# A change to a kernel

A Trainium2 kernel in raw Bass for eight cores. Each change is traced through the code before it is run; then its result is given, and at the end why.

## The inputs

From the reference program:

~~~python
D_MODEL = 1024
BATCH = 1
SEQ = 1024
DEPTH = 1
CHUNK = 64
MEM_LEN = 256
Q_BLOCK = 128
FOX_HEADS = 8
FOX_HEAD_DIM = 64
FOX_WIDTH = FOX_HEADS * FOX_HEAD_DIM
FORGET_BIAS = 2.0
SSM_GROUP = 16
SSM_WIDTH = 512
SSM_GROUPS = SSM_WIDTH // SSM_GROUP
SSM_STATE = 64
DT_MIN = 1e-3
DT_MAX = 1e-1
CA_HEADS = 8
CA_HEAD_DIM = 64
CA_WIDTH = CA_HEADS * CA_HEAD_DIM
CA_LEFT_CHUNKS = 8
CA_BAND = (CA_LEFT_CHUNKS + 1) * CHUNK
REL_MIN = -(CHUNK - 1)
REL_MAX = 4 * CHUNK
N_REL = REL_MAX - REL_MIN + 1
N_BRANCH = 3
XA_HEADS = 4
XA_HEAD_DIM = D_MODEL // XA_HEADS
D_FF = 2816
CONV_WIDTH = 3
DN_ALPHA = (2 * DEPTH) ** 0.25
DN_BETA = (8 * DEPTH) ** -0.25
LN_EPS = 1e-5
NEG_INF = -1e30
_SPLITS = (FOX_WIDTH, FOX_WIDTH, FOX_WIDTH, FOX_HEADS, SSM_WIDTH,
           CA_WIDTH, CA_WIDTH, CA_WIDTH, D_MODEL, D_MODEL, D_MODEL)
N_IN = sum(_SPLITS)
kernel_name = "hybrid_fox_s5_chunkattn_deepnorm"
~~~

The reference program's inputs, by name, type and shape, before any split over the cores:

~~~text
x: float32 [1, 1024, 1024]
mem: float32 [1, 256, 1024]
w_in: float32 [1, 1024, 6664]
b_in: float32 [1, 6664]
ssm_lambda_re: float32 [1, 32, 64]
ssm_lambda_im: float32 [1, 32, 64]
ssm_log_dt: float32 [1, 32]
ssm_b_re: float32 [1, 32, 64, 16]
ssm_b_im: float32 [1, 32, 64, 16]
ssm_c_re: float32 [1, 32, 16, 64]
ssm_c_im: float32 [1, 32, 16, 64]
ssm_d: float32 [1, 512]
ca_rel_bias: float32 [1, 8, 320]
w_fox_o: float32 [1, 512, 1024]
w_ssm_glu: float32 [1, 512, 2048]
w_ca_o: float32 [1, 512, 1024]
w_o: float32 [1, 1024, 1024]
xa_wq: float32 [1, 1024, 1024]
xa_wkv: float32 [1, 1024, 2048]
xa_wo: float32 [1, 1024, 1024]
ffn_w_up: float32 [1, 1024, 5632]
ffn_conv_w: float32 [1, 3, 2816]
ffn_conv_b: float32 [1, 2816]
ffn_w_down: float32 [1, 2816, 1024]
ln_g: float32 [1, 3, 1024]
ln_b: float32 [1, 3, 1024]
~~~

## The kernel

This version passes the check below. Parts that the changes do not touch are left out, as marked.

~~~python
from contextlib import ExitStack
import concourse.bass as bass
from concourse import mybir
F32 = mybir.dt.float32
F32R = mybir.dt.float32r
BF16 = mybir.dt.bfloat16
ALU = mybir.AluOpType
ACT = mybir.ActivationFunctionType
AXX = mybir.AxisListType.X
CORES = 8
P = 128
D = 1024
S = 1024
KD = D // P
# ... lines 15 to 17 left out
PAIRS = HEADS // 2
QN = S // CORES
HALO = 2
# ... lines 21 to 48 left out
STAGES = (("su", 2), ("fk", 2), ("fv", 2), ("ck", 2), ("cv", 2), ("fq", 2), ("cq", 2), ("gs", 4),
          ("glu", 4), ("gate", 8), ("foxo", 2), ("cao", 2), ("km", 4), ("wo", 4), ("vm", 3), ("xq", 4),
# ... lines 51 to 67 left out
                      for j in range(_count)]
PAIR0 = {}
for _m, (_name, _j, _) in enumerate(PAIR_LIST):
    PAIR0.setdefault(_name, _m)
PAIR_PIECE = {m: pcs for m, (_, _, pcs) in enumerate(PAIR_LIST)}
STAGE_PAIRS = {n: [m for m, (s, _, _) in enumerate(PAIR_LIST) if s == n] for n, _ in STAGES[5:]}
SLOT_END = {q // 2: m for m, pcs in PAIR_PIECE.items() for q in pcs}
def ring_place(q):
    return q % RING
UNSCALED = 2
EXTRA_HOMES = ((7, PAIR0["cao"]), (8, PAIR0["km"] - 1), (9, PAIR0["km"] - 1), (10, PAIR0["km"] - 1), (11, PAIR0["km"] - 1),
               (12, PAIR0["vl"]), (13, PAIR0["xo"]))
def homes():
    place, gate = {n: n % RAW_A for n in range(NA)}, {}
    free = [(-1, b) for b in range(7)] + sorted((m, b) for b, m in EXTRA_HOMES)
    for n in range(NA, N_SLOTS):
        gate[n], place[n] = free.pop(0)
        free = sorted(free + [(SLOT_END[n], place[n])])
    return place, gate
HOME, HOME_GATE = homes()
def pair_bank(m):
    name, j, _ = PAIR_LIST[m]
    if name == "vl":
        return 2
    if name in ("gs", "glu", "gate", "foxo", "cao"):
        return (2, 4, 5)[m % 3]
    if name in ("up", "down"):
        return 4 + (m - PAIR0["up"]) % 4
    return 4 + m % 2
PAIR_BANK = [pair_bank(m) for m in range(len(PAIR_LIST))]
PAIR_BEFORE = [max((k for k in range(m) if PAIR_BANK[k] == PAIR_BANK[m]), default=None)
               for m in range(len(PAIR_LIST))]
RAW_KB = (64.5, 72.5, 80.5, 96.5, 88.5, 104.5, 0, 8, 175.75, 189, 133.5, 141.5, 197, 16)
MEM_PAIRS = STAGE_PAIRS["km"] + STAGE_PAIRS["vm"] + STAGE_PAIRS["vl"]
MEM_SLOT = {m: PAIR_PIECE[m][0] // 2 for m in MEM_PAIRS}
MEM_SPLIT_STEP = PAIRS + 1
DOWN_PIECES = [q for m in STAGE_PAIRS["down"] for q in PAIR_PIECE[m]]
WD_RING, WD_AHEAD, WD_FROM = 8, 8, 16
piece_tiles = lambda d: 2 if d % 6 == 5 else 4
ACT_EMPTIES = ("fq", "cq", "gs", "gate", "km", "vm", "vl", "xq")
# ... lines 108 to 114 stand in the diff
OUTER = 7
FFM, FFT = 32, 256
OWN0, U1 = NPB, NPB + 4
SU_BLOCKS = len(BLOCKS)
for _s in range(2):
    BLOCKS += [(SLOT0["fk"] + _s, "fk", 2 * _s + f, c) for f in range(2) for c in range(2)]
for _s in range(2):
    BLOCKS += [(SLOT0["fv"] + _s, "fv", _s, b) for b in range(8)]
for _s in range(2):
    BLOCKS += [(SLOT0["ck"] + _s, "ck", 2 * _s + f, c) for f in range(2) for c in range(2)]
for _s in range(2):
    BLOCKS += [(SLOT0["cv"] + _s, "cv", _s, b) for b in range(6)]
FIRST = {}
for _j, (_s, _, _, _) in enumerate(BLOCKS):
    FIRST.setdefault(_s, _j)
N_BLOCKS = len(BLOCKS)
SPLIT_AFTER = {FIRST.get(_s + 1, N_BLOCKS) - 1: _s for _s in range(1, NA)}
SPLIT_AFTER[U1 + 2] = 0
def block_bank(j):
    if j < OUTER:
        return j if j < OUTER - 1 else 7
    return (j - OUTER) % 4 if j < SU_BLOCKS else j % 3
def bank_before(j):
    return max((i for i in range(j) if block_bank(i) == block_bank(j)), default=None)
SCAN_LAG = 3
HH_TILES, XRES_TILES, MBH_TILES, MBT_TILES = 2, 6, 10, 14
SCAN_BANK, SCAN_RING = 3, 4
assert KD * OWN <= 4 * 2 * VN
TABLE_GROUPS = ST // 2
TURN_AFTER = {FIRST[SLOT0["fk"] + 1] + _h: range(4 * _h, 4 * _h + 4) for _h in range(2)}
G_AFTER = {}
for _t, _b in enumerate([1, 1, 2, 2, 3, 3] + [4, 4, 5, 6, 7, 8, 9, 10, 10, 11]):
    G_AFTER.setdefault(FIRST[SLOT0["fk"] + 1] + _b, []).append(_t)
assert FIRST[SLOT0["fv"]] == FIRST[SLOT0["fk"] + 1] + 4
SCAN_AFTER = {FIRST[SLOT0["fv"] + 1] + 4 + 5 * k // 4: k for k in range(ST + SCAN_LAG)}
TWO_LAG = 2
TWO_AFTER = {FIRST[SLOT0["fv"] + 1] + 4 + 5 * n // 2: n for n in range(ST // 2 + TWO_LAG)}
UNITS = [("fox", -1)] + [("fox", h) for h in range(HEADS)] + [("ca", -1)] + [("ca", h) for h in range(HEADS)]
N_UNITS = len(UNITS)
STEPS = [[0]] + [[2 * i + 1, 2 * i + 2] for i in range(PAIRS)]
# ... lines 155 to 183 left out
def hybrid_layer(nc, xT, x_own, memT, w_slots, w_ff, b_ff, b_cols, su_bias, valid_u, valid_k, fox_halo_mask,
                 ca_mask, ca_halo_mask, halo_on, g_row, b_row, back_count, lam_re, lam_im, log_dt, b_re, b_im, c_re, c_im,
                 ssm_d, rel, rel_halo, conv, ln_cols, cum_scratch, out):
    with ExitStack() as ctx:
        sem = lambda name: ctx.enter_context(nc.semaphore(name))
# ... lines 189 to 210 left out
        IDN, ONES = at("IDN", 184, P), at("ONES", 184.5, P)
# ... lines 212 to 230 left out
        RAWS = [at(f"RAW{b}", kb, 2048) for b, kb in enumerate(RAW_KB)]
        SB = at("SB", 16, 2 * S)
        MB = [at(f"MB{b}", kb, S) for b, kb in enumerate((24, 28, 8, 12))]
# ... lines 234 to 236 left out
        HT = at("HT", 48.3125, 2 * P)
# ... lines 238 to 258 left out
        WDH = [at(f"WDH{b}", kb, PC, F32R) for b, kb in enumerate((35.5, 39.5, 52, 57, 165.5, 171.75, 125, 129.25))]
# ... lines 260 to 266 left out
        PS = ctx.enter_context(nc.psum_tensor("PS", [P, 8 * HALF], F32))
        bank = lambda b: PS[:, b * HALF:(b + 1) * HALF]
# ... lines 269 to 296 left out
        pair_done, pr_act, pr_dve = sem("pair_done"), sem("pair_emptied_by_act"), sem("pair_emptied_by_dve")
# ... lines 298 to 315 left out
        s_ready, s_sum, nmax, exp_done, rsum, p_ready = (sem("att_" + n) for n in (
            "scores", "summed", "nmax", "exp", "rsum", "p_ready"))
# ... lines 318 to 325 left out
        lns = [{n: sem(f"ln{k}_{n}") for n in ("mean", "centred", "squared", "var", "veps", "sqrt", "rstd",
                                               "normed0", "normed", "scaled0",
                                               "scaled", "masked")} for k in range(2)]
        ln3 = {n: sem("ln3_" + n) for n in ("params", "turned", "copied", "stats", "step", "sqrt",
                                              "scaled", "shifted")}
        xa = {n: sem("xa_" + n) for n in ("s", "max", "nmax", "exp", "rsum", "p", "t", "copied",
# ... lines 332 to 353 left out
        def emptied(m):
            return (pr_act if PAIR_LIST[m][0] in ACT_EMPTIES else pr_dve), emptied_count(m)
        def wait_banks(eng, m):
            if PAIR_BEFORE[m] is not None:
                eng.wait_ge(*emptied(PAIR_BEFORE[m]))
# ... lines 359 to 361 left out
        def act_mem_split(act):
            act.wait_ge(mem_loaded, 16)
            act.wait_ge(pv, HEADS)
            for h in range(2):
                c = slice(h * 4 * MEM, (h + 1) * 4 * MEM)
                act.activation(MH[:, c], MRAW[:, c], ACT.Copy).then_inc(mem_hi, 1)
        def dve_mem_split(dve):
            for h in range(2):
                c = slice(h * 4 * MEM, (h + 1) * 4 * MEM)
                dve.wait_ge(mem_hi, h + 1)
                dve.tensor_tensor(ML[:, c], MRAW[:, c], MH[:, c].bitcast(F32), ALU.subtract).then_inc(mem_lo, 1)
        def act_kv_split(act, i):
            n = MEM_SLOT[MEM_PAIRS[i]]
            act.wait_ge(raw[HOME[n]], 16 * loads_before(n))
            if i >= 2:
                act.wait_ge(pair_done, MEM_PAIRS[i - 2] + 1)
            else:
                act.wait_ge(pv, 2 * HEADS)
            for h in range(2):
                c = slice(h * PC, (h + 1) * PC)
                act.activation(WKH[i % 2][:, c], RAWS[HOME[n]][:, c], ACT.Copy).then_inc(mem_hi, 1)
        def dve_kv_split(dve, i):
            n = MEM_SLOT[MEM_PAIRS[i]]
            for h in range(2):
                c = slice(h * PC, (h + 1) * PC)
                dve.wait_ge(mem_hi, 2 + 2 * i + h + 1)
                dve.tensor_tensor(WKL[HOME[n]][:, c], RAWS[HOME[n]][:, c], WKH[i % 2][:, c].bitcast(F32),
                                  ALU.subtract).then_inc(mem_lo, 1)
        def wait_pair(eng, m):
            eng.wait_ge(pair_done, m + 1)
        def pe_pair(pe, m, x, ready=None):
            dst = pair_out(m)
            nk = x.shape[1]
            wait_banks(pe, m)
            wait_loaded(pe, m)
            for f in range(2):
                for k in range(nk):
                    if ready and f == 0 and k % 4 == 0:
                        pe.wait_ge(*ready(k // 4))
                    w = raw_piece(PAIR_PIECE[m][k // 4])
                    c0 = k % 4 * 256 + f * P
                    t = slice(HALO if f and PAIR_LIST[m][0] == "up" else 0, OWN)
                    mm = pe.matmul(dst[:, f, t], w[:, c0:c0 + P], x[:, k, t], start=(k == 0), stop=(k == nk - 1))
            mm.then_inc(pair_done, 1)
        def pe_unscaled_pair(pe, m):
            dst = pair_out(m, OWN + 1)
            wait_banks(pe, m)
            wait_loaded(pe, m)
# ... lines 410 to 416 stand in the diff
            mm.then_inc(pair_done, 1)
        def pe_su_bias(pe, j):
            _, _, a, b = BLOCKS[j]
            for part in (SUBH, SUBL):
                mm = pe.matmul(bank(block_bank(j))[:, 0:256], VROWR[:, P * b:P * b + P],
                               part[:, 256 * a:256 * a + 256], start=False, stop=(part is SUBL))
            mm.then_inc(blk_done, 1)
        def pe_first(pe):
            pe.wait_ge(wff_clear, 1)
            for _ in range(12):
                pe.matmul(bank(7)[:, 0:P], ONES[:, :], ONES[:, :], start=True, stop=True)
            for k in range(KD):
                for x_, w_, done in ((xh, wh, x_hi), (xh, wl, w0_lo), (xl, wh, x_lo)):
                    pe.wait_ge(done, k + 1)
                    for b in range(OUTER):
                        pe.matmul(bank(block_bank(b))[:, 0:256], x_[:, k, P * b:P * b + P], w0_slice(w_, k),
                                  start=(k == 0 and x_ is xh and w_ is wh), stop=False)
            pe.wait_ge(sub_hi, 2)
            pe.wait_ge(sub_lo, 1)
            for j in range(OUTER):
                pe_su_bias(pe, j)
            pe.wait_ge(wff_ready, 1)
            pe.wait_ge(xraw[KD - 1], 32)
            for k in range(KD):
                for c in range(S // FFT):
                    x0 = k * NX + K0 + FFT * c
                    mm = pe.matmul(bank(6)[FFM * c:FFM * c + FFM, 0:FFT], wf[:, k, :], XRAW[:, x0:x0 + FFT],
                                   start=(k == 0), stop=(k == KD - 1))
            mm.then_inc(ff_done, 1)
        def pe_own(pe, j):
            s, _, a, _ = BLOCKS[j]
            if j == OWN0 + 2:
                pe.wait_ge(raw[HOME[1]], 16)
            pe.wait_ge(blk_free, bank_before(j) + 1)
            for k in range(KD):
                w = raw_piece(2 * s + k // 4)
                c0 = k % 4 * 256 + a % 2 * P
                mm = pe.matmul(bank(block_bank(j))[:, 0:OWN], w[:, c0:c0 + P],
                               XRAW[:, k * NX + PRIOR:(k + 1) * NX], start=(k == 0), stop=(k == KD - 1))
            mm.then_inc(blk_done, 1)
        def pe_block(pe, j):
# ... lines 458 to 463 left out
            for k in range(KD):
                q, kk = 2 * s + k // 4, k % 4
                if kind in ("u", "fv", "cv"):
                    p0 = {"u": P * b, "fv": K0 + P * b, "cv": CA0 + (64 + P * (b - 1) if b else 0)}[kind]
                    w = slice(kk * 256, kk * 256 + 256)
# ... lines 469 to 472 left out
                else:
                    p0, n = {"fk": (K0 + HALF * b, HALF),
                             "ck": (CA0 + CK_CHUNK * b, CK_CHUNK)}[kind]
                    w = slice(kk * 256 + a % 2 * P, kk * 256 + a % 2 * P + P)
                    for i, (w_, x_) in enumerate(((wh, xh), (wh, xl), (wl, xh))):
# ... lines 478 to 483 left out
        def act_block(act, j):
            s, kind, a, b = BLOCKS[j]
            src = bank(block_bank(j))
            act.wait_ge(blk_done, j + 1)
            if kind in ("u", "fv", "cv"):
                dst = {"u": utok, "fv": vf, "cv": vc}[kind][:, b, 256 * a:256 * a + 256]
                act.activation(dst, src[:, 0:256], ACT.Copy).then_inc(blk_free, 1)
            else:
# ... lines 492 to 496 left out
                act.activation(dst, src[:, 0:n], ACT.Identity, bias=BC[:, c:c + 1],
# ... lines 498 to 510 left out
        def dve_prior(dve, t):
            g = bank(4 + t % 2)[:, 0:32 * NPB].rearrange("p (n c) -> p n c", c=16)
            b = lambda c: BBC[:, c * 256 + 16 * t:c * 256 + 16 * t + 16].unsqueeze(1).to_broadcast(
# ... lines 514 to 529 left out
        def pe_scan_in(pe, n):
# ... lines 531 to 534 left out
            for m in range(2):
                for k in (2 * n, 2 * n + 1):
                    i, tau = divmod(k, 4)
                    r = slice(32 * tau, 32 * tau + 32)
# ... lines 539 to 542 left out
        def pe_scan_out(pe, n):
# ... lines 544 to 547 left out
            for m in range(2):
                for k in (2 * n, 2 * n + 1):
                    r = slice(32 * (k % 4), 32 * (k % 4) + 32)
# ... lines 551 to 554 left out
        def dve_scan(dve, k):
# ... lines 556 to 566 left out
            if 0 <= k - 1 < ST:
# ... lines 568 to 572 left out
                decay = SP[:, 6 * ST + j:6 * ST + j + 1].to_broadcast([P, OWN])
# ... lines 574 to 618 left out
        def pe_scores(pe, step):
# ... lines 620 to 627 left out
            if h < 0:
                pe.wait_ge(qbd_ready, 1 if kind == "fox" else 2)
                for c in range(0, n, HALF):
                    w = min(HALF, n - c)
                    for p in range(PAIRS):
                        g = slice(HW * p, HW * p + HW)
# ... lines 634 to 638 left out
            for c in range(0, n, HALF):
                w = min(HALF, n - c)
                last = c + w == n
                for u in units:
                    r = slice(HD * (UNITS[u][1] % 2), HD * (UNITS[u][1] % 2) + HD)
# ... lines 644 to 652 left out
        def pe_turn(pe, u, g):
            if g == 0:
                pe.wait_ge(p_ready, u + 1)
            src = prob_tile(u)
            for i, (col, _) in enumerate(turns(u)[g]):
                mm = pe.transpose(turn_bank(u, g)[:, i * P:(i + 1) * P], src[:, col:col + P], IDN[:, :])
            mm.then_inc(t_ready, 1)
        def act_turn(act, u, g):
# ... lines 661 to 663 left out
            src = turn_bank(u, g)[:, 0:n * P].rearrange("p (b q) -> p b q", q=P)
            act.wait_ge(t_ready, 2 * u + g + 1)
            if h < 0:
                c0 = (0 if kind == "fox" else P) + 16 * b0
                act.activation(HT[:, c0:c0 + 16 * n].rearrange("p (b g r) -> p b g r", g=PAIRS, r=4),
                               src.rearrange("p b (g r) -> p b g r", r=HW)[:, :, :, 0:4],
                               ACT.Copy).then_inc(t_copied, 1)
            else:
# ... lines 672 to 674 left out
                act.activation(pt[:, h % 2, b0:b0 + n, HALO:OWN], src, ACT.Copy).then_inc(t_copied, 1)
        def pool_halo_cols(pool, i):
# ... lines 677 to 681 left out
            src = HT[:, c0 + 16 * b0:c0 + 16 * (b0 + n)].rearrange("p (b g q e) -> p g e b q", g=PAIRS, q=HALO, e=2)
            pool.tensor_copy(pt[:, :, 0:n, 0:HALO], src[:, i % PAIRS]).then_inc(ht_copied, 1)
        def pe_values(pe, step):
# ... lines 685 to 694 left out
            for b in range(8 if kind == "fox" else 6):
                for u in units:
                    h = UNITS[u][1]
                    hh = h % 2
                    rows, cols = slice(HD * hh, HD * hh + HD), slice(HD * h, HD * h + HD)
# ... lines 700 to 726 left out
            act.activation(dst[:, p, :], bank(3)[:, 0:OWN], ACT.Identity,
                           bias=BC[:, c:c + 1]).then_inc(o_copied, 1)
        def dve_rowmax(dve, u):
            kind, h = UNITS[u]
            n, b, c0 = unit_width(u), u % 2, score_col(u)
            if h < 0:
                dve.wait_ge(halo_ready, 1 if kind == "fox" else 2)
                bias = MBH[:, 0:n]
            else:
                v = head_index(u)
                if kind == "fox":
                    dve.wait_ge(mb_fox[v % MB_RING], 16 * (v // MB_RING + 1))
                else:
                    dve.wait_ge(ca_ready, v - HEADS + 1)
                bias = MB[v % MB_RING][:, 0:n]
                if v >= 2:
                    dve.wait_ge(t_ready, 2 * (unit_of_head(v - 2) + 1))
            dve.wait_ge(s_ready, u + 1)
            dve.tensor_tensor_reduce(prob_tile(u)[:, 0:n], PS[:, c0:c0 + n], bias, 1.0, LOWEST, ALU.add, ALU.max,
                                     MX[:, b:b + 1]).then_inc(s_sum, 1)
            dve.wait_ge(s_sum, u + 1)
            dve.tensor_scalar(MX[:, 2 + b:3 + b], MX[:, b:b + 1], -1.0, None, ALU.mult).then_inc(nmax, 1)
        def act_exp(act, u):
            n, b = unit_width(u), u % 2
            x = prob_tile(u)[:, 0:n]
            act.wait_ge(nmax, u + 1)
            act.activation(x, x, ACT.Exp, bias=MX[:, 2 + b:3 + b],
                           accum_out=MX[:, 4 + b:5 + b]).then_inc(exp_done, 1)
        def dve_normalise(dve, u):
            n, b = unit_width(u), u % 2
            x = prob_tile(u)[:, 0:n]
            dve.wait_ge(exp_done, u + 1)
            dve.reciprocal(MX[:, 6 + b:7 + b], MX[:, 4 + b:5 + b]).then_inc(rsum, 1)
            dve.wait_ge(rsum, u + 1)
            dve.tensor_scalar(x, x, MX[:, 6 + b:7 + b], None, ALU.mult).then_inc(p_ready, 1)
        def pe_sums(pe, dst, src, w, ready, done):
            for k in range(KD):
                if k % 2 == 0:
                    pe.wait_ge(*ready(k // 2))
# ... lines 766 to 776 stand in the diff
            pe_sums(pe, bank(0), x, w, ready, lns[which]["mean"])
            pe_variance(pe, which, x2, w)
# ... lines 779 to 787 stand in the diff
            t = lambda j: LNT[:, j * OWN:j * OWN + w]
            dve.wait_ge(ln["var"], 1)
            dve.tensor_scalar(t(0), bank(1)[:, 0:w], EPS[which], None, ALU.add).then_inc(ln["veps"], 1)
            dve.wait_ge(ln["sqrt"], 1)
            chain(dve.reciprocal(t(2), t(1)))
            chain(dve.tensor_tensor(t(3), t(2), t(2), ALU.mult))
            chain(dve.tensor_tensor(t(3), t(3), t(0), ALU.mult))
            chain(dve.tensor_scalar(t(3), t(3), -0.5, 1.5, ALU.mult, ALU.add))
            dve.tensor_tensor(t(2), t(2), t(3), ALU.mult).then_inc(ln["rstd"], 1)
            dve.wait_ge(ln["rstd"], 1)
            ln_normalise(dve, which, x, w, 0).then_inc(ln["normed0"], 1)
            dve.wait_ge(ln["normed0"], 1)
            for k in range(4):
                sc = dve.tensor_scalar(y[:, k, :], x[:, k, :], ln_col(which, 0, k), ln_col(which, 1, k), ALU.mult,
# ... lines 802 to 808 stand in the diff
        def ln_col(which, c, k):
            return LNC[:, (2 * which + c) * KD + k:(2 * which + c) * KD + k + 1]
        def ln_normalise(eng, which, x, w, h):
            return eng.tensor_tensor(x[:, halves_of(h), :], x[:, halves_of(h), :],
                                     LNT[:, 2 * OWN:2 * OWN + w].unsqueeze(1).to_broadcast([P, 4, w]), ALU.mult)
        def pool_ln_end(pool, which, x, w):
            pool.wait_ge(lns[which]["rstd"], 1)
            ln_normalise(pool, which, x, w, 1).then_inc(lns[which]["normed"], 1)
# ... lines 817 to 826 stand in the diff
            cp.then_inc(lns[1]["squared"], 1)
        def act_ln_sqrt(act, which, w):
            ln = lns[which]
            act.wait_ge(ln["veps"], 1)
            act.activation(LNT[:, OWN:OWN + w], LNT[:, 0:w], ACT.Sqrt).then_inc(ln["sqrt"], 1)
        def act_ln_scale(act, which, x, y, w):
            ln = lns[which]
            act.wait_ge(ln["normed"], 1)
            for k in range(4, KD):
                act.activation(y[:, k, :], x[:, k, :], ACT.Identity, bias=ln_col(which, 1, k),
                               scale=ln_col(which, 0, k)).then_inc(ln["scaled"], 1)
        def dve_ln_mask(dve):
            ln = lns[1]
            for h in range(2):
                ks = halves_of(h)
                dve.wait_ge(*((ln["scaled"], 4) if h else (ln["scaled0"], 1)))
                dve.tensor_scalar(xf[:, ks, 0:HALO], xf[:, ks, 0:HALO], DC[:, 6:7], None,
                                  ALU.mult).then_inc(ln["masked"], 1)
        ptx = v4(PTX, 2, 2, OWN)
# ... lines 846 to 852 stand in the diff
                        mm = pe.matmul(bank(X_BANK[0])[XHW * h:XHW * h + XHW, 0:MEM], qx[:, 2 * h + c2, 0:XHW],
                                       km[:, 2 * h + c2, :], start=(c2 == 0), stop=(c2 == 1))
            else:
                for c in range(2 * u - 2, 2 * u):
# ... lines 857 to 892 stand in the diff
            else:
                if u >= 3:
                    act.wait_ge(xa["pv"], u - 2)
# ... lines 896 to 902 stand in the diff
            if h == XH_HEADS - 1:
                pe.wait_ge(*emptied(PAIR0["vl"]))
            for c2 in range(2):
                f0 = (2 * h + c2) * P
                for c in range(2):
                    mm = pe.matmul(x_out(h)[:, c2, :], vm[:, c, f0:f0 + P], ptx[:, h % 2, c, :],
                                   start=(c == 0), stop=(c == 1))
            mm.then_inc(xa["pv"], 1)
        def act_x_values(act, h):
            act.wait_ge(xa["pv"], h + 1)
            act.activation(oxp[:, 2 * h:2 * h + 2, :], x_out(h), ACT.Copy).then_inc(xa["out"], 1)
        quarter = lambda t, j: t[:, j * 256:(j + 1) * 256]
        stat = lambda j: STATS[:, 24 + j:25 + j]
        def pe_turn_residual(pe):
            pe.wait_ge(lns[1]["masked"], 2)
            for k in range(KD):
                mm = pe.transpose(bank(2 + k // 4)[:, k % 4 * P:(k % 4 + 1) * P], xf[:, k, HALO:OWN], IDN[:, :])
                if k % 4 == 3:
                    mm.then_inc(ln3["turned"], 1)
        def act_residual(act):
            for h in range(2):
                act.wait_ge(ln3["turned"], h + 1)
                act.activation(XFT[:, h * HALF:(h + 1) * HALF], bank(2 + h), ACT.Copy).then_inc(ln3["copied"], 1)
        def pe_down(pe, m):
            wait_banks(pe, m)
            dst = bank(PAIR_BANK[m])[:, 0:256]
            j = m - PAIR0["down"]
            for k in range(FF_TILES):
                d = 6 * j + k // 4
                if k % 4 == 0:
                    pe.wait_ge(wd_lo, d + 1)
                if j == 0:
                    pe.wait_ge(hp_lo, k + 1)
                c0 = k % 4 * 256
                whi = WDH[d % WD_RING][:, c0:c0 + 256]
                q = PAIR_PIECE[m][k // 4]
                wlo = WDL[HOME[q // 2]][:, q % 2 * PC + c0:q % 2 * PC + c0 + 256]
                for i, (x, w) in enumerate(((HPH, whi), (HPH, wlo), (HPL, whi))):
                    mm = pe.matmul(dst, hp_tile(x, k), w, start=(k == 0 and i == 0), stop=(k == FF_TILES - 1 and i == 2))
# ... lines 942 to 947 left out
        def act_hp_split(act, k):
            act.wait_ge(*emptied(STAGE_PAIRS["up"][k]))
# ... lines 950 to 954 left out
        def act_down_split(act, d):
# ... lines 956 to 959 left out
            if d >= WD_RING:
                j, h = divmod(d - WD_RING, 6)
                if h == 5:
                    act.wait_ge(pair_done, PAIR0["down"] + j + 1)
# ... lines 964 to 974 left out
        def dve_down(dve, m):
            j = m - PAIR0["down"]
            if j == 0:
                dve.wait_ge(ln3["copied"], 2)
# ... lines 979 to 981 left out
            dve.wait_ge(*emptied(m))
# ... lines 983 to 1038 left out
        def _(pool):
# ... lines 1040 to 1043 left out
            pool.memset(IDN[:, :], 0.0)
# ... lines 1045 to 1049 left out
            pool.affine_select(out=IDN[:, :], in_=IDN[:, :], compare_op=ALU.not_equal, fill=1.0,
# ... lines 1051 to 1062 left out
            for dst, src in small:
                pool.dma_start(dst, src).then_inc(params, 16)
# ... lines 1065 to 1088 left out
            pool.memset(CAMH[:, :], 0.0).then_inc(halo_clear, 1)
            pool.wait_ge(halo_clear, 3)
            for r in range(4):
                pool.dma_start(CAMH[r:P:HW, :], halo_rows(ca_halo_mask, r)).then_inc(masks_in, 16)
            pool.memset(QBD["fox"][:, :], 0.0)
            pool.memset(QBD["ca"][:, :], 0.0).then_inc(pool_set, 1)
            pool.wait_ge(blk_done, N_BLOCKS)
            def rows(v):
                b = v % MB_RING
                if v >= MB_RING:
                    pool.wait_ge(s_sum, unit_of_head(v - MB_RING) + 1)
                if v < HEADS:
                    pool.dma_start(MB[b][:, :], cum_scratch[v:v + 1, :].partition_broadcast(P)).then_inc(mb_fox[b], 16)
                else:
                    pool.dma_start(MB[b][:, 0:CAQ], rel[v - HEADS]).then_inc(mb_ca[b], 16)
            def mask_rows(v):
                b = v % MB_RING
                pool.wait_ge(masks_in, 80)
                pool.wait_ge(mb_ca[b], 16 * ((v - HEADS) // MB_RING + 1))
                pool.tensor_tensor(MB[b][:, 0:CAQ], MB[b][:, 0:CAQ], CAM[:, :], ALU.add).then_inc(ca_ready, 1)
            for v in range(MB_RING):
                rows(v)
            for i in range(HEADS):
                pool_halo_cols(pool, i)
                for v in range(2 * i + MB_RING, min(2 * i + MB_RING + 2, 2 * HEADS)):
                    rows(v)
                if i == 0:
                    pool.wait_ge(s_sum, 1)
                    for r in range(4):
                        pool.dma_start(MBH[r:P:HW, 0:CAH], halo_rows(rel_halo, r)).then_inc(halo_in, 16)
                elif i == 1:
                    pool.wait_ge(halo_in, 192)
                    pool.wait_ge(masks_in, 80)
                    pool.tensor_tensor(MBH[:, 0:CAH], MBH[:, 0:CAH], CAMH[:, :], ALU.add).then_inc(halo_ready, 1)
                    pool.dma_start(MRAW[:, :].rearrange("p (k t) -> p k t", k=KD),
                                   memT.rearrange("k p t -> p k t")).then_inc(mem_loaded, 16)
                if HEADS <= 2 * i + 2 < 2 * HEADS:
                    pool.wait_ge(p_ready, unit_of_head(2 * i + 1) + 1)
                    for v in range(2 * i + 2, 2 * i + 4):
                        mask_rows(v)
# ... lines 1129 to 1135 stand in the diff
                pool.tensor_copy(ptx[:, h % 2, :, 0:HALO], src[:, :, h, :]).then_inc(xa["halo_cols"], 1)
            pool.wait_ge(xa["s"], XH_HEADS + 1)
            for dst, src in ((GROW, g_row), (BROW, b_row)):
                pool.dma_start(dst[:, :], src.partition_broadcast(P)).then_inc(ln3["params"], 16)
            pool_ln_end(pool, 1, rt, OWN)
        @block.scalar
        def _(act):
            act.dma_start(WFF[:, :], w_ff).then_inc(wff_loaded, 16)
            for dst, src in ((SP[:, 0:16], lam_re), (SP[:, 16:32], lam_im), (SP[:, 32:48], log_dt)):
                act.dma_start(dst, src).then_inc(rates, 16)
            act.dma_start(VROW[32:33, :], valid_u).then_inc(sub_loaded, 16)
            act.dma_start(SUB[32:33, :], su_bias).then_inc(sub_loaded, 16)
            act.wait_ge(wff_loaded, 16)
            act.wait_ge(wff_clear, 1)
            act.activation(wf[:, :, 0:8], v3(WFF, KD, 8), ACT.Copy).then_inc(wff_ready, 1)
            for k in range(KD):
                act.wait_ge(xraw[k], 32)
                act.activation(w0_slice(wh, k), w0_slice(raw_piece, k), ACT.Copy).then_inc(w0_hi, 1)
                act.activation(xh[:, k, :], XRAW[:, k * NX:(k + 1) * NX], ACT.Copy).then_inc(x_hi, 1)
                if k == 0:
                    act.wait_ge(rates, 48)
                    act.activation(spv(4), spv(2), ACT.Exp).then_inc(sa, 1)
                elif k == 1:
                    act.wait_ge(su, EXP_STEP)
                    act.activation(spv(6), spv(5), ACT.Exp).then_inc(sa, 1)
                    act.activation(spv(23), spv(5), ACT.Exp, scale=float(P)).then_inc(sa, 1)
                elif k == 4:
                    act.wait_ge(su, SIN_STEP)
                    act.activation(spv(11), spv(9), ACT.Sin)
                    act.activation(spv(12), spv(10), ACT.Sin).then_inc(sa, 1)
            act.wait_ge(sub_loaded, 32)
            act.wait_ge(bias_clear, 3)
            act.activation(SUBH[32:33, :], SUB[32:33, :], ACT.Copy).then_inc(sub_hi, 1)
            act.activation(VROWR[32:33, :], VROW[32:33, :], ACT.Copy).then_inc(sub_hi, 1)
            for q in range(2, RING):
                split_hi(act, q)
            for j in range(OWN0):
                act_block(act, j)
            act.wait_ge(params, 16 * N_SMALL)
            for j in range(OWN0, U1):
# ... lines 1176 to 1206 left out
            def after_pair(m):
                stage, j, _ = PAIR_LIST[m]
                two = slice(2 * j, 2 * j + 2)
# ... lines 1210 to 1225 left out
                elif stage == "glu":
                    if j >= 2:
                        act.wait_ge(*emptied(m - 2))
# ... lines 1229 to 1231 left out
                elif stage == "xq":
# ... lines 1233 to 1240 left out
            for step, (before, behind) in enumerate(FILL):
# ... lines 1242 to 1256 left out
            for i, m in enumerate(STAGE_PAIRS["km"]):
                after_pair(m)
                act_kv_split(act, i + 2)
            for j, m in enumerate(STAGE_PAIRS["vm"]):
# ... lines 1261 to 1268 left out
            for m in STAGE_PAIRS["xq"]:
                after_pair(m)
            for u in range(XH_HEADS + 1):
                act_x_exp(act, u)
            for u in range(XH_HEADS + 1):
                act_x_turn(act, u)
                if u >= 2:
                    act_x_values(act, u - 2)
                if u == 2:
                    after_pair(PAIR0["vl"])
            act_x_values(act, XH_HEADS - 1)
            act.wait_ge(xa["out"], XH_HEADS)
# ... lines 1281 to 1285 left out
            for i, m in enumerate(STAGE_PAIRS["up"]):
# ... lines 1287 to 1302 left out
        def _(pe):
# ... lines 1304 to 1306 left out
            for j in range(U1, N_BLOCKS):
                if j == FIRST[SLOT0["fk"]]:
# ... lines 1309 to 1311 left out
                    for c in range(2):
                        for i in range(4):
                            t, q = divmod(4 * c + i, 2)
                            mm = pe.transpose(bank(6 + c)[:, i * P:(i + 1) * P],
                                              BP[:, q * 512 + t * P:q * 512 + (t + 1) * P], IDN[:, :])
                        mm.then_inc(bt_turned, 1)
                pe_block(pe, j)
                for n in TURN_AFTER.get(j, ()):
# ... lines 1320 to 1325 left out
                    for i in range(4):
                        mm = pe.transpose(bank(4 + n % 4)[:, i * P:(i + 1) * P],
                                          TT_[:, (4 * g + i) * P:(4 * g + i + 1) * P], IDN[:, :])
# ... lines 1329 to 1356 left out
            pe.wait_ge(*emptied(PAIR0["cq"] + 1))
            for step, (before, behind) in enumerate(FILL):
                for u in STEPS[step]:
                    pe_turn(pe, u, 0)
                    pe_turn(pe, u, 1)
                for m in before:
                    filler(m)
                if step + 1 < len(STEPS):
                    pe_scores(pe, step + 1)
                pe_values(pe, step)
                for m in behind:
                    filler(m)
            for m in STAGE_PAIRS["cao"]:
                filler(m)
            mh, ml = v3(MH, KD, MEM), v3(ML, KD, MEM)
            def memory_pair(m):
                dst = pair_out(m, 256)
                i = MEM_PAIRS.index(m)
                whi, wlo = WKH[i % 2], WKL[HOME[MEM_SLOT[m]]]
                wait_banks(pe, m)
                for f in range(2):
                    fs = slice(f * P, (f + 1) * P)
                    for k in range(KD):
                        if f == 0 and k % 4 == 0:
                            pe.wait_ge(mem_lo, 2 + 2 * i + k // 4 + 1)
                        ks = slice(k * 256, (k + 1) * 256)
                        for t, (w, x) in enumerate(((whi, mh), (whi, ml), (wlo, mh))):
                            a, b = ((w[:, ks][:, fs], x[:, k, :]) if PAIR_LIST[m][0] == "km"
                                    else (x[:, k, fs], w[:, ks]))
                            mm = pe.matmul(dst[:, f, :], a, b, start=(k == 0 and t == 0), stop=(k == KD - 1 and t == 2))
                mm.then_inc(pair_done, 1)
            pe.wait_ge(mem_lo, 2)
            for m in STAGE_PAIRS["km"]:
                memory_pair(m)
            for m in STAGE_PAIRS["wo"]:
                pe_pair(pe, m, mgd, lambda i: (merged, 2 * i + 2))
            for j, m in enumerate(STAGE_PAIRS["vm"]):
                memory_pair(m)
                if j == 0:
                    pe_sums(pe, bank(0), rt, OWN, lambda i: emptied(PAIR0["wo"] + i), lns[0]["mean"])
                elif j == 1:
# ... lines 1398 to 1404 stand in the diff
            for u in range(XH_HEADS + 1):
                pe_x_turn(pe, u)
                if u >= 2:
                    pe_x_values(pe, u - 2)
            pe_x_values(pe, XH_HEADS - 1)
            for m in STAGE_PAIRS["xo"]:
                pe_pair(pe, m, oxp, lambda i: (xa["out"], 2 * i + 2))
            pe_ln(pe, 1, rt, sq, OWN, lambda i: emptied(PAIR0["xo"] + i))
            for i, m in enumerate(STAGE_PAIRS["up"]):
                if i == 2:
                    pe_turn_residual(pe)
                if i < UNSCALED:
                    pe_unscaled_pair(pe, m)
                else:
                    pe_pair(pe, m, xf, lambda i: (lns[1]["masked"], i + 1))
            for m in STAGE_PAIRS["down"]:
                pe_down(pe, m)
        @block.vector
        def _(dve):
            count = {"su": 0, "dv": 0}
            def link(ins):
                count["su"] += 1
                ins.then_inc(su, 1)
                dve.wait_ge(su, count["su"])
            def chain(ins):
                count["dv"] += 1
                ins.then_inc(dv, 1)
                dve.wait_ge(dv, count["dv"])
            v = spv
            E = lambda c, m: PRM[:, :].rearrange("p (t n) -> p t n", n=NPRM)[:, :, 8 * c + m]
            Eb = lambda c, m, n: PRM[:, :].rearrange("p (t n) -> p t n", n=NPRM)[
                :, :, 8 * c + m:8 * c + m + 1].to_broadcast([P, ST, n])
            TT, TS, STT = dve.tensor_tensor, dve.tensor_scalar, dve.scalar_tensor_tensor
            def rates_in():
                link(dve.memset(DC[:, 5:6], 1.0))
                dve.wait_ge(rates, 48)
                link(TS(v(3), v(0), -1e-4, None, ALU.min))
                dve.wait_ge(sa, 1)
                link(TT(v(5), v(3), v(4), ALU.mult))
# ... lines 1444 to 1527 left out
            gb = lambda a: v(a).unsqueeze(2).to_broadcast([P, 16, 16])
# ... lines 1529 to 1531 left out
            for c, (x1, x2, op) in enumerate(((br, bi, ALU.subtract), (bi, br, ALU.add))):
                TT(t3(BTMP[:, 0:256]), x2, gb(20), ALU.mult)
                link(TT(t3(BBAR[:, c * 256:(c + 1) * 256]), x1, gb(19), ALU.mult))
                link(TT(BBC[:, c * 256:(c + 1) * 256], BBAR[:, c * 256:(c + 1) * 256], BTMP[:, 0:256], op))
                for g in range(2):
                    r = slice(64 * g, 64 * g + 64)
# ... lines 1538 to 1562 left out
            def forget_sums():
# ... lines 1564 to 1566 left out
                link(dve.tensor_tensor_scan(FFE[0:8, :], DC[0:8, 5:6].to_broadcast([8, S]),
# ... lines 1568 to 1570 left out
            def start_state():
# ... lines 1572 to 1576 left out
                last = lambda c: vt[:, :, c, P - 1:P].to_broadcast([P, ST, NPB])
# ... lines 1578 to 1619 left out
            def after_pair(m):
                stage, j, _ = PAIR_LIST[m]
                two = slice(2 * j, 2 * j + 2)
# ... lines 1623 to 1629 left out
                if stage == "glu":
                    g, t = gates[:, 8 + j, :], tg[:, j % 2, 0, :]
                    dve.wait_ge(glu_sig, j + 1)
                    if j == 0:
                        dve.wait_ge(*emptied(STAGE_PAIRS["gs"][-1]))
                    STT(tg[:, j % 2, 1, :], t, 1.0, ps[:, 0, :], ALU.add, ALU.mult).then_inc(pr_dve, 1)
                    dve.wait_ge(*emptied(m))
                    chain(STT(g, g, 1.0, tg[:, j % 2, 1, :], ALU.add, ALU.mult))
                elif stage == "foxo":
                    g = gates[:, two, :]
                    if j == 0:
                        dve.wait_ge(*emptied(STAGE_PAIRS["gate"][-1]))
                    STT(g, g, 1.0, ps, ALU.add, ALU.mult).then_inc(pr_dve, 1)
                    dve.wait_ge(*emptied(m))
                    chain(STT(g, gates[:, 8 + 2 * j:10 + 2 * j, :], 0.5, g, ALU.mult, ALU.add))
                elif stage == "cao":
                    g = gates[:, 16 + 2 * j:18 + 2 * j, :]
                    STT(g, g, 1.0, ps, ALU.add, ALU.mult).then_inc(pr_dve, 1)
                    dve.wait_ge(*emptied(m))
# ... lines 1649 to 1653 left out
            def halo_queries(kind, q):
                dve.wait_ge(*emptied(PAIR0["fq" if kind == "fox" else "cq"] + 1))
                for h in range(HEADS):
                    p, hh = divmod(h, 2)
                    r = slice(HD * hh, HD * hh + HD)
# ... lines 1659 to 1666 left out
            for step, (before, behind) in enumerate(FILL):
# ... lines 1668 to 1678 left out
            for m in STAGE_PAIRS["cao"]:
                after_pair(m)
                if m - PAIR0["cao"] in (0, 3):
                    dve_kv_split(dve, (m - PAIR0["cao"]) // 3)
# ... lines 1683 to 1686 left out
            for j, m in enumerate(STAGE_PAIRS["vm"]):
# ... lines 1688 to 1694 left out
            for m in STAGE_PAIRS["xq"]:
                after_pair(m)
            for u in range(XH_HEADS + 1):
                dve_x_max(dve, u)
            for u in range(XH_HEADS + 1):
                dve_x_normalise(dve, u)
# ... lines 1701 to 1708 left out
            for i, m in enumerate(STAGE_PAIRS["up"]):
# ... lines 1710 to 1714 left out
                if i < UNSCALED:
# ... lines 1716 to 1719 left out
                    dve.tensor_copy(shift.unsqueeze(2), ps[:, :, OWN:OWN + 1])
# ... lines 1721 to 1747 left out
            for j, m in enumerate(STAGE_PAIRS["down"]):
# ... lines 1749 to 1752 left out
def kernel(**inputs):
# ... lines 1754 to 1770 left out
    mats = {"foxo": g["w_fox_o"][0], "cao": g["w_ca_o"][0], "wo": g["w_o"][0], "km": kv[:, :D], "vm": kv[:, D:], "vl": kv[:, D + 3 * 256:],
            "xq": g["xa_wq"][0], "xo": g["xa_wo"][0], **{n: w for n, (w, _) in part.items()}}
# ... lines 1773 to 1841 left out
~~~

## The check

Each version is built for the chip and then run in the instruction-level simulator with its race detector on. The run must end, and the outputs must be finite and agree with the reference within bounds. A version can fail by a data race, a semaphore race, a deadlock, NaN or inf, wrong values, a read of memory that it has not written, or a refusal by the build. The simulator fills memory that was never written with NaN and refuses most reads of bytes that still belong to an earlier tile.

## Change 1, to the kernel above

~~~diff
--- before.py
+++ after.py
@@ -108,7 +108,8 @@
 def emptied_count(m):
     act = PAIR_LIST[m][0] in ACT_EMPTIES
     return sum((PAIR_LIST[k][0] in ACT_EMPTIES) == act for k in range(m + 1))
-X_BANK, XT_BANK, XV_BANK = (0, 1, 4, 5, 6), (7, 6), (0, 1)
+X_ORDER = (1, 2, 0, 3, 4)
+X_BANK, XT_BANK, XV_BANK = (0, 1, 3, 4, 5), (7, 6), (0, 1)
 CK_CHUNK = CAK // 2
 BLOCKS = [(0, "u", 0, b) for b in range(NPB)] + [(f // 2, "o", f, 0) for f in range(4)]
 BLOCKS += [(1, "u", 1, b) for b in range(NPB)]
@@ -410,7 +411,7 @@
             for f in range(2):
                 for k in range(KD):
                     if f == 0 and k % 4 == 0:
-                        pe.wait_ge(*((lns[1]["squared"] if k else lns[1]["centred"]), 3))
+                        pe.wait_ge(*((lns[1]["squared"] if k else lns[1]["centred"]), 5))
                     w = raw_piece(PAIR_PIECE[m][k // 4])
                     c0 = k % 4 * 256 + f * P
                     mm = pe.matmul(dst[:, f, :], w[:, c0:c0 + P], cg[:, k, :], start=(k == 0), stop=(k == KD - 1))
@@ -766,11 +767,13 @@
                 mm = pe.matmul(dst[:, 0:w], ONES[:, :], src[:, k, :], start=(k == 0), stop=(k == KD - 1))
             mm.then_inc(done, 1)
         halves_of = lambda h: slice(4 * h, 4 * h + 4)
+        ln_parts = lambda which: [slice(c, c + (4, 2)[which]) for c in range(0, KD, (4, 2)[which])]
         def pe_variance(pe, which, x2, w):
             ln = lns[which]
+            n = (4, 2)[which]
             for k in range(KD):
-                if k % 4 == 0:
-                    pe.wait_ge(ln["squared"], k // 4 + 1)
+                if k % n == 0:
+                    pe.wait_ge(ln["squared"], k // n + 1)
                 mm = pe.matmul(bank(1)[:, 0:w], ONES[:, :], x2[:, k, :], start=(k == 0), stop=(k == KD - 1))
             mm.then_inc(ln["var"], 1)
         def pe_ln(pe, which, x, x2, w, ready):
@@ -779,9 +782,9 @@
         def dve_ln_begin(dve, which, x, w):
             ln = lns[which]
             dve.wait_ge(ln["mean"], 1)
-            for h in range(2):
-                dve.tensor_tensor(x[:, halves_of(h), :], x[:, halves_of(h), :],
-                                  bank(0)[:, 0:w].unsqueeze(1).to_broadcast([P, 4, w]),
+            for ks in ln_parts(which):
+                dve.tensor_tensor(x[:, ks, :], x[:, ks, :],
+                                  bank(0)[:, 0:w].unsqueeze(1).to_broadcast([P, (4, 2)[which], w]),
                                   ALU.subtract).then_inc(ln["centred"], 1)
         def dve_ln_end(dve, which, x, y, w, chain):
             ln = lns[which]
@@ -802,7 +805,7 @@
                                        ALU.add)
             sc.then_inc(ln["scaled0"], 1)
         def dve_ln_gain(dve):
-            dve.wait_ge(lns[1]["centred"], 1)
+            dve.wait_ge(lns[1]["centred"], 2)
             for k in range(4):
                 cp = dve.tensor_scalar(cg[:, k, 0:OWN], rt[:, k, :], ln_col(1, 0, k), None, ALU.mult)
             cp.then_inc(lns[1]["centred"], 1)
@@ -817,10 +820,9 @@
         def act_ln_begin(act, which, x, x2, w):
             ln = lns[which]
             act.activation(WARM[:, :], DC[:, 5:6], ACT.Sqrt)
-            for h in range(2):
-                act.wait_ge(ln["centred"], h + 1)
-                act.activation(x2[:, halves_of(h), :], x[:, halves_of(h), :], ACT.Square).then_inc(
-                    ln["squared"], 1)
+            for i, ks in enumerate(ln_parts(which)):
+                act.wait_ge(ln["centred"], i + 1)
+                act.activation(x2[:, ks, :], x[:, ks, :], ACT.Square).then_inc(ln["squared"], 1)
         def act_ln_gain(act):
             for k in range(4, KD):
                 cp = act.activation(cg[:, k, 0:OWN], rt[:, k, :], ACT.Copy, scale=ln_col(1, 0, k))
@@ -846,7 +848,9 @@
         km, vm = v3(KM, KD, MEM), v3(VM, 2, D)
         x_prob = lambda u: SXH[:, :] if u == 0 else SX[:, (u - 1) * MEM:u * MEM]
         x_col = lambda r, j, u: MXX[r, j * (XH_HEADS + 1) + u:j * (XH_HEADS + 1) + u + 1]
-        def pe_x_scores(pe, u):
+        def pe_x_scores(pe, n):
+            u = X_ORDER[n]
+            pe.wait_ge(*emptied(PAIR0["xq"] + (u - 1 if u else 3)))
             if u == 0:
                 for c2 in range(2):
                     for h in range(XH_HEADS):
@@ -857,36 +861,38 @@
                     mm = pe.matmul(bank(X_BANK[u])[:, 0:MEM], qx[:, c, HALO:OWN], km[:, c, :],
                                    start=(c == 2 * u - 2), stop=(c == 2 * u - 1))
             mm.then_inc(xa["s"], 1)
-        def dve_x_max(dve, u):
-            r = slice(0, P)
-            dve.wait_ge(xa["s"], u + 1)
+        def dve_x_max(dve, n):
+            u, r = X_ORDER[n], slice(0, P)
+            dve.wait_ge(xa["s"], n + 1)
             dve.reduce_max(x_col(r, 0, u), bank(X_BANK[u])[r, 0:MEM], AXX).then_inc(xa["max"], 1)
-            dve.wait_ge(xa["max"], u + 1)
+            dve.wait_ge(xa["max"], n + 1)
             dve.tensor_scalar(x_col(r, 1, u), x_col(r, 0, u), -1.0, None, ALU.mult).then_inc(xa["nmax"], 1)
-        def act_x_exp(act, u):
-            r = slice(0, P)
-            act.wait_ge(xa["nmax"], u + 1)
+        def act_x_exp(act, n):
+            u, r = X_ORDER[n], slice(0, P)
+            act.wait_ge(xa["nmax"], n + 1)
             act.activation(x_prob(u)[r, :], bank(X_BANK[u])[r, 0:MEM], ACT.Exp, bias=x_col(r, 1, u),
                            accum_out=x_col(r, 2, u)).then_inc(xa["exp"], 1)
-        def dve_x_normalise(dve, u):
-            r = slice(0, P)
-            dve.wait_ge(xa["exp"], u + 1)
+        def dve_x_normalise(dve, n):
+            u, r = X_ORDER[n], slice(0, P)
+            dve.wait_ge(xa["exp"], n + 1)
             dve.reciprocal(x_col(r, 3, u), x_col(r, 2, u)).then_inc(xa["rsum"], 1)
-            dve.wait_ge(xa["rsum"], u + 1)
+            dve.wait_ge(xa["rsum"], n + 1)
             x = x_prob(u)[r, :]
             dve.tensor_scalar(x, x, x_col(r, 3, u), None, ALU.mult).then_inc(xa["p"], 1)
-        def pe_x_turn(pe, u):
-            pe.wait_ge(xa["p"], u + 1)
-            if u == 1:
+        def pe_x_turn(pe, n):
+            u = X_ORDER[n]
+            pe.wait_ge(xa["p"], n + 1)
+            if n == 1:
                 pe.wait_ge(xa["exp"], XH_HEADS + 1)
-            if u >= 2:
-                pe.wait_ge(xa["copied"], u - 1)
+            if n >= 2:
+                pe.wait_ge(xa["copied"], n - 1)
             for c in range(2):
-                mm = pe.transpose(bank(XT_BANK[u % 2])[:, c * P:(c + 1) * P], x_prob(u)[:, c * P:(c + 1) * P], IDN[:, :])
+                mm = pe.transpose(bank(XT_BANK[n % 2])[:, c * P:(c + 1) * P], x_prob(u)[:, c * P:(c + 1) * P], IDN[:, :])
             mm.then_inc(xa["t"], 1)
-        def act_x_turn(act, u):
-            src = bank(XT_BANK[u % 2])[:, 0:2 * P].rearrange("p (b q) -> p b q", q=P)
-            act.wait_ge(xa["t"], u + 1)
+        def act_x_turn(act, n):
+            u = X_ORDER[n]
+            src = bank(XT_BANK[n % 2])[:, 0:2 * P].rearrange("p (b q) -> p b q", q=P)
+            act.wait_ge(xa["t"], n + 1)
             if u == 0:
                 act.activation(HTX[:, :].rearrange("p (b h q) -> p b h q", b=2, h=XH_HEADS),
                                src.rearrange("p b (h r) -> p b h r", r=XHW)[:, :, :, 0:HALO], ACT.Copy).then_inc(xa["copied"], 1)
@@ -896,7 +902,7 @@
                 act.activation(ptx[:, (u - 1) % 2, :, HALO:OWN], src, ACT.Copy).then_inc(xa["copied"], 1)
         x_out = lambda h: bank(XV_BANK[h % 2]).rearrange("p (c n) -> p c n", c=2)[:, :, 0:OWN]
         def pe_x_values(pe, h):
-            pe.wait_ge(xa["copied"], h + 2)
+            pe.wait_ge(xa["copied"], X_ORDER.index(max(h + 1, 2)) + 1 if h > 1 else X_ORDER.index(0) + 1)
             pe.wait_ge(xa["halo_cols"], h + 1)
             if h >= 2:
                 pe.wait_ge(xa["out"], h - 1)
@@ -1129,7 +1135,7 @@
             pool.wait_ge(pv, 2 * HEADS)
             pool_ln_end(pool, 0, rt, OWN)
             for h in range(XH_HEADS):
-                pool.wait_ge(xa["copied"], 1)
+                pool.wait_ge(xa["copied"], X_ORDER.index(0) + 1)
                 if h >= 2:
                     pool.wait_ge(xa["pv"], h - 1)
                 src = HTX[:, :].rearrange("p (b h q) -> p b h q", q=HALO, h=XH_HEADS)
@@ -1398,7 +1404,6 @@
                     pe_variance(pe, 0, sq, OWN)
             for m in STAGE_PAIRS["xq"]:
                 pe_pair(pe, m, xf, lambda i: (lns[0]["scaled"], 4) if i else (lns[0]["scaled0"], 1))
-            pe.wait_ge(*emptied(PAIR0["xq"] + 3))
             for u in range(XH_HEADS + 1):
                 pe_x_scores(pe, u)
             memory_pair(PAIR0["vl"])
~~~

### Trace

1. Hunks in order.
   - `X_ORDER = (1, 2, 0, 3, 4)`; `X_BANK` goes from (0,1,4,5,6) to (0,1,3,4,5).
   - `pe_unscaled_pair`: waits on `lns[1]` `centred`/`squared` go from 3 to 5.
   - `ln_parts`, `pe_variance`: two parts of four tiles for norm 0, four parts of two tiles for norm 1.
   - `dve_ln_begin`: the parts, each adding to `centred`.
   - `dve_ln_gain`: waits `centred` 2 where it was 1.
   - `act_ln_begin`: the same parts, adding to `squared`.
   - `pe_x_scores`: step n maps to unit u, with a wait on one xq pair.
   - `dve_x_max`, `act_x_exp`, `dve_x_normalise`, `pe_x_turn`, `act_x_turn`: semaphores count by n, data goes by u, transpose banks go by n.
   - `pe_x_values`: new `copied` threshold.
   - Pool: `copied` wait from 1 to 3.
   - PE: the single wait on the last xq pair is removed.

2. Norm 0 counts. `(4, 2)[0]` is 4, so the slices are 0:4 and 4:8, `centred` reaches 2 and `squared` reaches 2. `pe_variance` waits 1 at k=0 and 2 at k=4. These are the old numbers.

3. Norm 1 counts. The slices are 0:2, 2:4, 4:6 and 6:8. DVE raises `centred` 1..4. ACT waits 1, 2, 3, 4 and raises `squared` 1..4. PE waits `squared` 1 at k=0, 2 at k=2, 3 at k=4 and 4 at k=6, each before the two tiles it reads. The broadcast shape `[P, 2, w]` matches `x[:, ks, :]` with two tiles.

4. Does the gain on DVE read finished tiles? It reads `rt[:, k, :]` for k 0..3, written by parts 0 and 1, and `dve.wait_ge(lns[1]["centred"], 2)` requires both. The increments come from one engine whose queue is strict FIFO by the Trainium skill's PSUM page, so value 2 means those two. The gain's own increment is the fifth. PE's wait of 5 at k=0 therefore covers the gain's writes to `cg` tiles 0..3.

5. Does the gain on ACT read finished tiles? It reads `rt` tiles 4..7. The increments give 4 from `act_ln_begin` plus `cp.then_inc(lns[1]["squared"], 1)`, so 5 marks the gain. If the call follows `act_ln_begin`, its wait for `centred` 4 covers the tiles. The call sites are left out, but the hunk does not alter them. Could the gain's increment stand in for part 4 in `pe_variance`? In that order the fifth comes after the fourth on the same queue, so it cannot.

6. Could `pool_ln_end` overwrite `rt` tiles 4..7 while ACT still squares them? It waits `rstd`, which follows `sqrt`, `veps` and `var`. `var` follows PE's wait for `squared` 4, so all four squares are done. The ACT gain's place before the sqrt is in left-out lines and is unchanged.

7. Score operands. n=0: u=1 reads `qx` tiles 0 and 1, produced by xq pair 0; the wait is `PAIR0["xq"] + 0`. n=1: u=2 reads tiles 2 and 3, pair 1. n=2: u=0 reads all eight tiles, and the wait is pair 3. n=3: u=3 reads tiles 4 and 5, pair 2. n=4: u=4 reads tiles 6 and 7, pair 3. `emptied` counts `pr_act` cumulatively in pair order, and the km pairs come earlier on that same semaphore, so `km` is covered as well. The lines where ACT writes `qx` are left out; the old wait already took that increment as the end of a pair.

8. Score banks. u=1 writes bank 1 while ACT may still read xq pairs 2 and 3. Those lie in banks 4 and 5 (`4 + m % 2`), so there is no conflict. Bank 1's last content was the norm 0 variance, read by DVE before `veps`; the xq matmuls waited for `scaled0`, which comes after it. Bank 0 held the mean and was read by `dve_ln_begin` before that too.

9. Bank 3 is the new home. Its shown prior use is `bank(3)[:, 0:OWN]`, read by ACT and counted by `o_copied`, whose outputs feed foxo and cao. Those pairs, the merge and wo all finish before xq. Later, `pe_turn_residual` writes bank 3 for k 4..7 after `masked` 2. That follows xo, which follows the exponentials. Both ends are ordered.

10. Banks 4 and 5 for u=3 and u=4. n=2 has already made PE wait for xq pair 3 to be emptied, and pair 3's count includes pair 2. So neither bank has an ACT reader left. xo later writes 4 and 5 after `xa["out"]`, and PE has waited `exp` 5 at turn n=1. `vl` uses bank 2, which is not a score bank.

11. Softmax counts. `xa["s"]`, `max`, `nmax`, `exp`, `rsum` and `p` are raised once per n, each waited at n+1. Columns of `MXX` and `x_prob(u)` go by u, so n=2 uses column 0 and `SXH` throughout. X_ORDER is a permutation, so all five are filled once.

12. Turns. n=0 bank 7, n=1 bank 6, n=2 bank 7 after `copied` 1, n=3 bank 6 after `copied` 2, n=4 bank 7 after `copied` 3. Each threshold is the copy of step n-2, which read that bank. ACT waits `t` n+1.

13. Values. h=0: `copied` 3, which includes u=1 at step 0 and the halo unit at step 2. h=1: 3, which includes u=2 at step 1. h=2: `max(3,2)` is 3, index 3, threshold 4. h=3: index 4, threshold 5. Pool's `HTX` read waits `copied` 3, exactly unit 0's copy. PE also waits `halo_cols` h+1.

14. `ptx` reuse and circular waits. u=3 overwrites slot 0 after `pv` 1; PE issues values(0) after turn n=2, before turn n=3. u=4 needs `pv` 2, from values(1) after turn n=3. Values(0) needs ACT turns 0..2 and Pool's first copy, and neither waits for `pv`. Values(2) waits `out` 1, done by ACT after its turn 2. Values(3) waits `out` 2 and the emptying of `vl`; ACT does that emptying after turn 2, and PE had issued `vl` before all turns. No cycle appears.

15. Output banks. Values(0) and (1) write banks 0 and 1, whose scores were u=0 and u=1; `exp` 5 was waited at turn n=1, so both DVE and ACT reads are over. Values(2) and (3) wait for the earlier ACT copies.

16. Weighing. The riskiest new access is the early score write at n=0 and n=1 without all xq pairs emptied. It is closed by `pe.wait_ge(*emptied(PAIR0["xq"] + (u - 1 if u else 3)))` and by banks 1 and 3 being apart from 4 and 5. What remains is a left-out line that might still use an old norm 1 count. The printed lines show no fault, so the forecast is that the version passes.

Verdict before the run: it passes the check (chance of passing: 90 in 100).

### Result

The version passed the check.

## Why change 1 passed

A near version failed with a data race:

~~~text
PsumBankConflict: PSUM bank conflict (core 0): Activation READ(PS) and the earlier PE WRITE(PS) both use PSUM bank 4, partitions 0-31, and nothing orders them: the earlier instruction is PE instruction #2817 and engine Activation is only synchronized with PE instructions through #2813.
Prior Instruction I-4639 :  PE Matmult out=[dt.float32@PS_set+2048:[[4096, 128], [1, 256]]] in=[dt.float32@KM_149_set+768:[[2048, 128], [1, 256]], dt.float32@QX_151_set+392:[[1040, 128], [1, 128]]] start_tensor_calc=False stop_tensor_calc=True tile_size=(128, 128) tile_position=(0, 0)  update:S[xa_s]++1
[cut]
~~~

From that version to this one:

~~~diff
--- before.py
+++ after.py
@@ -110,5 +110,5 @@
     return sum((PAIR_LIST[k][0] in ACT_EMPTIES) == act for k in range(m + 1))
 X_ORDER = (1, 2, 0, 3, 4)
-X_BANK, XT_BANK, XV_BANK = (0, 1, 4, 5, 6), (7, 6), (0, 1)
+X_BANK, XT_BANK, XV_BANK = (0, 1, 3, 4, 5), (7, 6), (0, 1)
 CK_CHUNK = CAK // 2
 BLOCKS = [(0, "u", 0, b) for b in range(NPB)] + [(f // 2, "o", f, 0) for f in range(4)]
~~~

The place most easily broken is the second score step, n=1, u=2. The change removes `pe.wait_ge(*emptied(PAIR0["xq"] + 3))` ahead of all scores. PE now waits only for `PAIR0["xq"] + (u - 1 if u else 3)`, here xq pair 1. Pairs 2 and 3 have been computed but may not have been emptied by Activation, and `return 4 + m % 2` puts them in banks 4 and 5.

`X_BANK = (0, 1, 3, 4, 5)` keeps this right: u=1 and u=2 write banks 1 and 3. Units 3 and 4 write banks 4 and 5 only after n=2 has waited for pair 3, whose cumulative count includes pair 2.

The near version differs only in `X_BANK = (0, 1, 4, 5, 6)`, so u=2 wrote bank 4. In its message, PS offset 2048 is 4 × 512, KM offset 768 is 3 × 256 and QX offset 392 is 3 × 130 + 2. That is tile 3, the closing matmul of u=2. The Activation read is likely the emptying of the later xq pair in bank 4.

The deciding rule is in the message and the Trainium skill's PSUM page: two engines' accesses to one bank and quadrant must be ordered.

The trace in hindsight. The forecast was right. Step 8, with step 10, decided it: early scores stay out of banks 4 and 5. Step 8 itself spoke only of u=1; bank 3 for u=2 is joined to the argument in step 16.

Step 9 is false in "Its shown prior use is `bank(3)[:, 0:OWN]`": printed lines also give bank 3 to block 3 through `return j if j < OUTER - 1 else 7`, to later blocks through `(j - OUTER) % 4`, and to `SCAN_BANK`.

Step 4 rests on the left-out call site of `dve_ln_gain`, which must follow `dve_ln_begin` for the gain's increment to be the fifth; steps 5 and 6 rest on left-out call sites of the Activation gain, step 7 on left-out `qx` writes, and step 9 partly on left-out merge lines. The pass settles those doubts for the simulator only; no chip run is shown.

To carry over. When one wait for the last pair is split into waits per pair, list the PSUM banks of pairs computed but not yet emptied, and check that each early write lands outside them.
